# A change to a kernel

A Trainium2 kernel in raw Bass. Each change is traced through the code before it is run; then its result is given, and at the end why.

## The inputs

From the reference program:

~~~python
D_MODEL = 1024
BATCH = 1
SEQ = 1024
DEPTH = 1
RET_HEADS = 4
RET_DK = 128
RET_DV = 256
GLA_HEADS = 4
GLA_DK = 128
GLA_DV = 256
GLA_GATE_RANK = 16
GLA_GATE_NORMALIZER = 16.0
CHUNK = 128
N_BRANCHES = 2
N_EXPERTS = 16
EC_CAPACITY_FACTOR = 2
D_FF = 2816
ROPE_THETA = 10000.0
NORM_EPS = 1e-6
RET_QK = RET_HEADS * RET_DK
RET_V = RET_HEADS * RET_DV
GLA_QK = GLA_HEADS * GLA_DK
GLA_V = GLA_HEADS * GLA_DV
IN_SPLITS = (RET_QK, RET_QK, RET_V, RET_V,
             GLA_QK, GLA_QK, GLA_V, GLA_V, 2 * GLA_GATE_RANK,
             N_BRANCHES * D_MODEL)
D_IN = sum(IN_SPLITS)
kernel_name = 'hybrid_retention_gla_ec_moe_encoder'
_drawn_inputs = setup_inputs
def setup_inputs(seed: int = 0) -> dict:
    key = jax.random.key(seed)
    ks = jax.random.split(key, 24)
    L, D = DEPTH, D_MODEL
    f32 = jnp.float32
    def dense(k, shape, fan_in):
        return jax.random.normal(k, shape, f32) * fan_in ** -0.5
    def gain(k, shape):
        return 1.0 + 0.02 * jax.random.normal(k, shape, f32)
    gamma0 = 1.0 - 2.0 ** (-5.0 - np.arange(RET_HEADS))
    logit0 = jnp.asarray(np.log(gamma0) - np.log1p(-gamma0), f32)
    return {
        'x': jax.random.normal(ks[0], (BATCH, SEQ, D), f32),
        'positions': jnp.broadcast_to(jnp.arange(SEQ, dtype=jnp.int32), (BATCH, SEQ)),
        'norm_mix': gain(ks[1], (L, D)),
        'w_in': dense(ks[2], (L, D, D_IN), D),
        'ret_decay_fwd': logit0 + 0.05 * jax.random.normal(ks[3], (L, RET_HEADS), f32),
        'ret_decay_bwd': logit0 + 0.05 * jax.random.normal(ks[4], (L, RET_HEADS), f32),
        'ret_norm': gain(ks[5], (L, RET_V)),
        'gla_gate_w_fwd': dense(ks[6], (L, GLA_GATE_RANK, GLA_QK), GLA_GATE_RANK),
        'gla_gate_b_fwd': 0.1 * jax.random.normal(ks[7], (L, GLA_QK), f32),
        'gla_gate_w_bwd': dense(ks[8], (L, GLA_GATE_RANK, GLA_QK), GLA_GATE_RANK),
        'gla_gate_b_bwd': 0.1 * jax.random.normal(ks[9], (L, GLA_QK), f32),
        'gla_norm': gain(ks[10], (L, GLA_V)),
        'w_branch_ret': dense(ks[11], (L, RET_V, D), RET_V),
        'w_branch_gla': dense(ks[12], (L, GLA_V, D), GLA_V),
        'w_out': dense(ks[13], (L, D, D), D),
        'norm_ffn': gain(ks[14], (L, D)),
        'w_router': dense(ks[15], (L, D, N_EXPERTS), D),
        'w_gate': dense(ks[16], (L, N_EXPERTS, D, D_FF), D),
        'w_up': dense(ks[17], (L, N_EXPERTS, D, D_FF), D),
        'w_down': dense(ks[18], (L, N_EXPERTS, D_FF, D), D_FF),
        'norm_final': gain(ks[19], (D,)),
    }
def setup_inputs(seed=0):
    import zlib
    import numpy as np
    out = dict(_drawn_inputs(seed))
    spreads = {}
    factors = {'ret_norm': 5.868,
     'gla_gate_b_fwd': 4.179,
     'gla_gate_b_bwd': 4.279,
     'gla_norm': 6.069,
     'norm_ffn': 3.961,
     'norm_final': 2.833}
    for name, (base, spread) in spreads.items():
        noise = np.random.default_rng([zlib.crc32(name.encode()), seed]).standard_normal(out[name].shape)
        drawn = base * np.exp(spread * noise) if base else spread * noise
        out[name] = jnp.asarray(drawn.astype(out[name].dtype))
    for name, factor in factors.items():
        out[name] = (out[name] * factor).astype(out[name].dtype)
    return out
~~~

## The kernel

This version passes the check below. Parts that the changes do not touch are left out, as marked.

~~~python
import itertools
from contextlib import ExitStack
import numpy as np
import concourse.bass as bass
from concourse import mybir
ALU = mybir.AluOpType
ACT = mybir.ActivationFunctionType
F32 = mybir.dt.float32
F32R = mybir.dt.float32r
I32 = mybir.dt.int32
U32 = mybir.dt.uint32
AX_X = mybir.AxisListType.X
P = 128
SEQ = 1024
D = 1024
NT = SEQ // P
KC = D // P
HEADS = 4
# ... lines 19 to 21 left out
EXPERTS = 16
D_FF = 2816
CAPACITY = 2 * SEQ // EXPERTS
# ... lines 25 to 31 left out
C_IDENT, C_AHEAD, C_BEHIND, C_ROW = 0, 128, 256, 384
# ... lines 33 to 53 left out
class Chain:
    def __init__(self, eng, sem):
        self.eng, self.sem, self.base, self.n = eng, sem, 0, 0
    def start(self, base=0):
        self.base, self.n = base, 0
    def mark(self, ins):
        self.n += 1
        ins.then_inc(self.sem, 1)
    def wait(self):
        self.eng.wait_ge(self.sem, self.base + self.n)
    def link(self, ins):
        self.mark(ins)
        self.wait()
# ... lines 67 to 79 left out
def mixer(nc, sems, x_in, x, consts, norm_mix, w_in, decay, ret_norm, positions, gate_w, gate_b, gla_norm, w_branches,
          w_out, norm_ffn, w_router, cst, store, affinity, sums, x_mid, h_mid):
    HD, SLOTS, RAW = 2 * HEADS, 3, 2
    GROUPS = ((0, 1), (1, 2), (2, 4), (4, NT))
    MID_GROUPS = ((0, 2), (2, 4), (4, 6), (6, 7), (7, 8))
    HALF = SEQ // 2
# ... lines 86 to 89 left out
    def middle_of(hd):
# ... lines 91 to 98 left out
        if hd == HEADS - 1:
            low = [("L", 0, 0), ("L", 0, 1)]
# ... lines 101 to 146 left out
    nth_work = {u: n for n, u in enumerate(works)}
# ... lines 148 to 150 left out
    for n, s in enumerate(slot_of):
# ... lines 152 to 154 left out
    nth_lit = {u: n for n, u in enumerate(lit)}
    with ExitStack() as ctx:
        sb = lambda n, s, d=F32: ctx.enter_context(nc.sbuf_tensor(f"m_{n}", s, d))
        sem = lambda n: sems.enter_context(nc.semaphore(f"m_{n}"))
        psum = lambda n, s: ctx.enter_context(nc.psum_tensor(f"m_{n}", s, F32))
        hT = [sb(f"hT{k}", [P, KC, SEQ], F32R) for k in range(2)]
        hT_at = nc.sbuf_base - 8 * KC * SEQ
# ... lines 162 to 165 left out
        lit_sb = sb("lit", [P, 4, HALF])
        stage = sb("stage", [P, 4, HALF])
        stage_at = nc.sbuf_base - 4 * 4 * HALF
# ... lines 169 to 172 left out
        router = sb("router", [P, KC, EXPERTS])
# ... lines 174 to 182 left out
        logit = sb("logit", [P, NT, EXPERTS])
        peak = sb("peak", [P, 3, NT])
        proj = [psum(f"proj{b}", [P, HALF]) for b in range(2)]
        work = [psum(f"work{b}", [P, HALF]) for b in range(2)]
# ... lines 187 to 193 left out
        qk_raw = at("qk_raw", area_at, 0, [P, 2, SEQ])
        swapped_sb = at("swapped", area_at, 0, [P, 4, HALF])
        curve = at("curve", area_at, 2048, [P, 2, SEQ])
        tmp = at("tmp", area_at, 4096, [P, 2, SEQ])
        qd = at("qd", area_at, 6144, [P, 2, SEQ])
        kd = at("kd", area_at, 8192, [P, 2, SEQ])
        qw = at("qw", area_at, 10240, [P, 2, SEQ])
# ... lines 201 to 206 left out
        oT = [at(f"oT{k}", area_at, 16384 + 2048 * k, [P, 2, SEQ], F32R) for k in range(2)]
# ... lines 208 to 211 left out
        pos_i = at("pos_i", area_at, 10240, [P, SEQ], I32)
        merged = at("merged", area_at, 0, [P, KC, SEQ])
        mT = [at(f"mT{k}", area_at, 8192 * k, [P, KC, SEQ], F32R) for k in range(2)]
        gla_sum = at("gla_sum", area_at, 16384, [P, 4, HALF])
# ... lines 216 to 219 left out
        low_rank = store[0:33, :]
        gate_all = (cst[0:33, C_AHEAD:C_AHEAD + HEADS * DK], gate_back[:])
        ident = cst[:, C_IDENT:C_IDENT + P]
# ... lines 223 to 275 left out
        mid_rooted = sem("mid_rooted")
        h_normed = sem("h_normed")
        routed = sem("routed")
        x_stored = sem("x_stored")
        h_stored = [sem(f"h_stored{i}") for i in range(4)]
        stored = [(x_stored, 16 * NT)] + [(s, 16 * (NT // 4)) for s in h_stored]
# ... lines 282 to 287 stand in the diff
            return proj[nth_unit[u] % 2]
        def work_bank(u):
            return work[nth_work[u] % 2]
        def wait_proj(eng, u):
            eng.wait_ge(proj_done, nth_unit[u] + 1)
        def wait_work(eng, u):
            eng.wait_ge(work_done, nth_work[u] + 1)
# ... lines 295 to 298 left out
        def proj_took(ins, u):
            ins.then_inc(proj_taken[nth_unit[u] % 2], 1)
        def work_took(ins, u):
            ins.then_inc(work_taken[nth_work[u] % 2], 1)
        def wait_slot_free(eng, n):
            if freed_by[n] is None:
                if slot_of[n] == SLOTS:
                    for i in range(4):
                        eng.wait_ge(summed[i], 16 * 4 * HD)
                return
            kind, hd, i = blocks[freed_by[n]]
            if kind == "A":
                last = max(k for k, (w, _) in enumerate(qk_order(hd)) if w == i)
# ... lines 312 to 332 left out
        def _(sp):
            w = w_in[0].rearrange("(c p) n -> p c n", p=P)
            def load(n):
# ... lines 336 to 342 left out
                elif kind == "E":
                    src = w_branches[b][0][h * DV:(h + 1) * DV, i * HALF:(i + 1) * HALF
                                           ].rearrange("(c p) n -> p c n", p=P)
                elif kind == "O":
                    c = 1 if hd == 2 else 0
                    src = w_out[0][2 * P * i:2 * P * (i + 1), c * HALF:(c + 1) * HALF
# ... lines 349 to 360 left out
                with nc.allow_non_contiguous_dma(reason="128-byte rows of the gate's low rank"):
                    sp.dma_start(dst, src).then_inc(w_loaded[n % RAW], 16)
            sp.dma_start(cst[:, 0:P], consts[:, 0:P]).then_inc(gain_in, 16)
            with nc.allow_non_contiguous_dma(reason="a column of gains"):
# ... lines 365 to 370 left out
            sp.dma_start(pos_i[:], positions.to_broadcast([P, SEQ])).then_inc(table_in, 16)
            for k in range(2):
                sp.dma_start(lg[:, k, :], decay[k].to_broadcast([P, HEADS])).then_inc(table_in, 16)
            for b, gain in enumerate((ret_norm, gla_norm)):
                sp.dma_start(gains[b][:], gain).then_inc(small_in, 16)
            sp.dma_start(router[:], w_router[0].rearrange("(c p) n -> p c n", p=P)).then_inc(small_in, 16)
            with nc.allow_non_contiguous_dma(reason="a column of gains"):
# ... lines 378 to 386 left out
        def _(pool):
            def add_sum(hd, u):
# ... lines 389 to 391 left out
                dst = sums[hd // HEADS][j, :, half * HALF:(half + 1) * HALF]
                if hd % HEADS:
                    pool.wait_ge(summed[n % 4], 16 * ((n - 16) // 4 + 1))
                    pool.dma_start(dst, stage[:, n % 4], accum_op=ALU.add).then_inc(summed[n % 4], 16)
# ... lines 396 to 405 left out
            for hd in range(HD - 1):
# ... lines 407 to 409 left out
            for j in range(KC):
                if j == 0:
                    pool.wait_ge(keys_weighted, 2 * HEADS)
                if j == 4:
                    wait_work(pool, ("K", HD - 1, 3))
                if j == 6:
                    pool.wait_ge(out_done, NT * HD)
                pool.dma_start(merged[:, j, :], sums[0][j]).then_inc(r_in[j], 16)
            for u in range(16):
                add_sum(HD - 1, u)
            wait_sums(HD - 1)
            wait_proj(pool, ("E", HD - 1, 15))
# ... lines 422 to 433 left out
        def _(act):
            chain = Chain(act, act_chain)
            split = itertools.count()
            def split_high():
# ... lines 438 to 441 left out
                nc.scalar.activation(w_part[s][0][:, 0:width], w_raw[n % RAW][:, 0:width], ACT.Copy).then_inc(w_high, 1)
# ... lines 443 to 506 left out
            def high_of_flip(hd, i):
# ... lines 508 to 510 left out
                nc.scalar.activation(oT[0][:, i // 2, at], lit_sb[:, n % 4], ACT.Copy).then_inc(o_high, 1)
            def take_keys(hd):
                for i in range(2):
# ... lines 514 to 516 left out
                    for k in range(2):
                        ins = nc.scalar.activation(kw[:, 4 * i:4 * i + 4, k, :], src, ACT.Copy,
                                                   scale=cols[:, hd, k:k + 1])
                    work_took(ins, u)
            def read_gate(hd, i):
# ... lines 522 to 525 left out
                ins = nc.scalar.activation(tmp[:, i // 2, (i % 2) * HALF:(i % 2) * HALF + HALF], work_bank(u)[:], ACT.Abs)
# ... lines 527 to 530 left out
                else:
                    ins.then_inc(z_read, 1)
# ... lines 533 to 580 left out
            chain.link(nc.scalar.activation(lt[:, 0], lg[:], ACT.Abs))
            chain.link(nc.scalar.activation(lt[:, 0], lt[:, 0], ACT.Exp, scale=-1.0))
# ... lines 583 to 588 left out
            nc.scalar.activation(dec_ret[:], lt[:, 3], ACT.Exp, scale=float(P))
            for k in range(2):
                nc.scalar.activation(cols[:, :, k], lt[:, 3, k, :], ACT.Exp, scale=cst[:, C_COL + k:C_COL + k + 1])
            for h in range(HEADS):
                for k in range(2):
                    ins = nc.scalar.activation(rows[:, h, k, :], cst[:, C_ROW + k * P:C_ROW + (k + 1) * P], ACT.Exp,
                                               scale=lt[:, 3, k, h:h + 1])
            ins.then_inc(act_tables, 1)
            act.wait_ge(angles_done, 1)
            nc.scalar.activation(curve[:], curve[:], ACT.Sin).then_inc(act_tables, 1)
            for hd in range(HD):
# ... lines 600 to 630 left out
                for u in middle_of(hd):
# ... lines 632 to 635 left out
                    elif u[0] == "L":
                        at = slice(u[2] * HALF, (u[2] + 1) * HALF)
                        wait_proj(act, u)
                        proj_took(nc.scalar.activation(low_rank[0:2 * RANK, at], proj_bank(u)[0:2 * RANK, :], ACT.Copy), u)
                    elif u[0] == "Z":
# ... lines 641 to 643 left out
                if HEADS <= nxt < HD:
                    chain.wait()
                    chain.link(nc.scalar.activation(tmp[:], tmp[:], ACT.Exp, scale=-1.0))
# ... lines 647 to 658 left out
            for u in TAIL:
                if u[0] == "R":
                    light(u)
                else:
                    take_sum(HD - 1, u[2])
                if u == ("E", HD - 1, 0):
                    high_of_flip(HD - 1, 3)
                for _ in range(REFILL.get(u, 0)):
                    split_high()
            def high_of_merged(i):
                act.wait_ge(gated, i + 1)
                at = slice((i % 2) * HALF, (i % 2) * HALF + HALF)
                nc.scalar.activation(mT[0][:, i // 2, at], gla_sum[:, i % 4], ACT.Copy).then_inc(m_high, 1)
# ... lines 672 to 678 left out
            def square_mid(t, c):
# ... lines 680 to 682 left out
                nc.scalar.activation(lit_sb[:, 0], x_t[:, t, c * HALF:(c + 1) * HALF], ACT.Square,
                                     accum_out=stat[:, c, t:t + 1]).then_inc(mid_squared, 1)
            def copy_x(t, c):
# ... lines 686 to 689 left out
                work_took(nc.scalar.activation(xT_sb[:, t % 4, c * HALF:(c + 1) * HALF], work_bank(u)[:], ACT.Copy), u)
# ... lines 691 to 705 left out
                square_mid(t, 0)
            for t in range(NT):
                square_mid(t, 1)
                copy_x(t, 1)
                if t + 2 < NT:
                    copy_x(t + 2, 0)
# ... lines 712 to 723 stand in the diff
            split = itertools.count()
            def split_low():
                n = next(split)
                s, width = slot_of[n], block_width(n)
                dve.wait_ge(w_high, n + 1)
                nc.vector.tensor_tensor(w_part[s][1][:, 0:width], w_raw[n % RAW][:, 0:width],
                                        w_part[s][0][:, 0:width], ALU.subtract).then_inc(w_split, 1)
            def root_of_x(g):
                at = slice(*GROUPS[g])
                dve.wait_ge(x_squared, GROUPS[g][1])
                nc.vector.tensor_scalar(stat[:, 3, at], stat[:, 0, at], 1.0 / D, EPS, ALU.mult, ALU.add
# ... lines 735 to 740 left out
            def h_low_of(t):
                for half in range(2):
# ... lines 743 to 745 left out
                    work_took(nc.vector.tensor_tensor(hT[1][at], work_bank(u)[:].rearrange("p (c n) -> p c n", n=P),
                                                      hT[0][at], ALU.subtract), u)
            def rope_first(w):
# ... lines 749 to 753 left out
                chain.link(nc.vector.tensor_tensor(other, other, curve[:, 1, :], ALU.mult))
                nc.vector.tensor_tensor(dst, dst, other, ALU.add).then_inc(roped, 2)
            def rope(hd, i):
                u = ("A", hd, i)
                w, half = qk_order(hd)[i]
                at = slice(half * HALF, half * HALF + HALF)
# ... lines 760 to 763 left out
                chain.link(nc.vector.tensor_tensor(swapped_sb[:, i, :], swapped_sb[:, i, :], curve[:, 1, at], ALU.mult))
                wait_proj_taken(dve, u)
                nc.vector.tensor_tensor(dst, dst, swapped_sb[:, i, :], ALU.add).then_inc(roped, 1)
            def step_state(hd, i):
                u = ("S", hd, i)
                wait_work(dve, u)
                src, back = work_bank(u), NT - 2 - i
# ... lines 771 to 777 left out
                nc.vector.scalar_tensor_tensor(out=states[:, 0, i, :], in0=states[:, 0, i - 1, :], scalar=d_f,
                                               in1=src[:, 0:DV], op0=ALU.mult, op1=ALU.add)
                work_took(nc.vector.scalar_tensor_tensor(out=states[:, 1, back, :], in0=states[:, 1, back + 1, :],
                                                         scalar=d_b, in1=src[:, DV:2 * DV], op0=ALU.mult,
                                                         op1=ALU.add), u)
            def take_scores(hd, part):
                if is_ret(hd):
                    if part == 0:
                        for i in range(2):
                            u = ("Q", hd, i)
                            wait_work(dve, u)
                            work_took(nc.vector.tensor_tensor(probs_of(hd)[:, 4 * i:4 * i + 4, :],
                                                              work_bank(u)[:].rearrange("p (n i) -> p n i", i=P),
# ... lines 791 to 793 left out
                for i in (2 * part, 2 * part + 1):
                    u = ("Q", hd, i)
                    wait_work(dve, u)
                    src = work_bank(u)[:].rearrange("p (n w i) -> p n w i", n=2, w=2)
                    for k, c in enumerate((C_UPTO, C_AFTER)):
                        mask = cst[:, c:c + P].bitcast(U32).unsqueeze(1).to_broadcast([P, 2, P])
                        ins = nc.vector.copy_predicated(probs_of(hd)[:, 2 * i:2 * i + 2, :], mask, src[:, :, k, :])
                        if k == 0:
                            chain.link(ins)
                    work_took(ins, u)
# ... lines 804 to 807 left out
            def fold_gate(hd, i):
                u = ("Z", hd, i)
# ... lines 810 to 812 left out
                work_took(nc.vector.tensor_scalar(curve[:, i // 2, (i % 2) * HALF:(i % 2) * HALF + HALF], work_bank(u)[:],
                                                  0.0, 1.0 / GATE_NORMALIZER, ALU.min, ALU.mult), u)
            def log_gate(hd):
                dve.wait_ge(decay_logs, hd - HEADS + 1)
                chain.link(nc.vector.scalar_tensor_tensor(out=tmp[:], in0=tmp[:], scalar=-1.0 / GATE_NORMALIZER, in1=curve[:],
                                                          op0=ALU.mult, op1=ALU.add))
            def sum_gate(k):
                one = cst[:, C_ONE:C_ONE + 1].to_broadcast([P, P])
                for n in range(NT):
                    to, of = curve[:, k, n * P:(n + 1) * P], tmp[:, k, n * P:(n + 1) * P]
                    if k:
                        to, of = to[:, ::-1], of[:, ::-1]
                    ins = nc.vector.tensor_tensor_scan(to, one, of, 0.0, ALU.mult, ALU.add)
                chain.mark(ins)
# ... lines 827 to 842 left out
            def weigh_rows(hd):
# ... lines 844 to 846 left out
                for k in range(2):
                    ins = nc.vector.tensor_tensor(qw[:, k, :].rearrange("p (n i) -> p n i", i=P),
                                                  qd[:, 0, :].rearrange("p (n i) -> p n i", i=P),
                                                  rows[:, hd:hd + 1, k, :].to_broadcast([P, NT, P]), ALU.mult)
                ins.then_inc(q_weighted, 1)
            def head_stats(hd):
                for n in range(NT):
# ... lines 854 to 856 left out
                    chain.mark(nc.vector.bn_stats(bn[:, n, :], out[:, n, :]))
# ... lines 858 to 861 left out
                if is_ret(hd):
                    nc.vector.tensor_scalar(small[:, 0, :], mv[:, :, 1], EPS, None, ALU.add).then_inc(squares_done, 1)
# ... lines 864 to 868 left out
            def head_norm(hd):
                dve.wait_ge(rooted, hd + 1)
                inverse_root(nc, chain, small[:, 2, :], small[:, 1, :], small[:, 0, :], small[:, 3, :])
                for n in range(NT):
                    if is_ret(hd):
                        ins = nc.vector.tensor_scalar(o_n[:, n, :], out[:, n, :], mv[:, n, 0:1], small[:, 2, n:n + 1],
                                                      ALU.subtract, ALU.mult)
                    else:
                        ins = nc.vector.tensor_scalar(o_n[:, n, :], out[:, n, :], small[:, 2, n:n + 1], None, ALU.mult)
                    if n % 2:
                        ins.then_inc(out_normed, 1)
# ... lines 880 to 902 left out
            def gate_gla(i):
# ... lines 904 to 911 left out
                nc.vector.tensor_tensor(gla_sum[:, i % 4], gla_sum[:, i % 4], merged[at], ALU.add).then_inc(gated, 1)
# ... lines 913 to 939 left out
            def decay_rates():
# ... lines 941 to 943 left out
                for h in range(HEADS):
                    chain.link(nc.vector.tensor_scalar(dists[:, h, :], cst[:, C_AHEAD:C_AHEAD + P], lt[:, 3, 0, h:h + 1],
                                                       None, ALU.mult))
                    ins = nc.vector.scalar_tensor_tensor(out=dists[:, h, :], in0=cst[:, C_BEHIND:C_BEHIND + P],
                                                         scalar=lt[:, 3, 1, h:h + 1], in1=dists[:, h, :],
                                                         op0=ALU.mult, op1=ALU.add)
                ins.then_inc(tables_done, 1)
            nc.vector.memset(ones[:], 1.0).then_inc(ones_ready, 1)
            dve.wait_ge(gain_in, 32)
            for kc in range(KC):
                ins = nc.vector.tensor_scalar(diag[:, kc, :], ident, mix_gain[:, kc:kc + 1], None, ALU.mult)
            ins.then_inc(diag_done, 1)
# ... lines 956 to 980 left out
            split_low()
            take_turns(first, second)
            split_low()
# ... lines 984 to 992 left out
            for hd in range(HD):
                nxt = hd + 1
                if hd:
                    split_low()
# ... lines 997 to 1001 left out
                split_low()
# ... lines 1003 to 1005 left out
                if not is_ret(hd):
                    for i in range(4):
                        u = ("K", hd, i)
                        wait_work(dve, u)
                        work_took(nc.vector.tensor_copy(kw[:, 2 * i:2 * i + 2].rearrange("p n w d -> p (n w d)"),
                                                        work_bank(u)[:]), u)
                take_scores(hd, 0)
                split_low()
                take_scores(hd, 1)
                split_low()
                if hd:
                    split_low()
                else:
                    dve.wait_ge(small_in, 64)
                    nc.vector.tensor_tensor(router[:], router[:],
                                            ffn_gain[:].unsqueeze(2).to_broadcast([P, KC, EXPERTS]), ALU.mult
                                            ).then_inc(router_ready, 1)
                def after_fill(u):
# ... lines 1024 to 1027 left out
                    if u[0] in "AR" and u[2] % 2 or u == ("L", 0, 1):
                        split_low()
                held = None
                for u in middle_of(hd):
# ... lines 1032 to 1037 left out
                    if u[0] == "Z":
# ... lines 1039 to 1045 left out
                decays = HEADS <= nxt < HD
# ... lines 1047 to 1051 left out
                split_low()
# ... lines 1053 to 1063 left out
            split_low()
            for u in TAIL:
                if u[0] == "R":
                    gate_ret(u[2])
                for _ in range(REFILL.get(u, 0)):
                    split_low()
            for i in range(16):
# ... lines 1071 to 1073 left out
                if i % 2:
                    split_low()
            low_of_merged(15)
            def take_mid(q, i):
                t, c = (4 * q + i, 0) if q < 2 else (i, 1)
                at = (slice(None), t, slice(c * HALF, (c + 1) * HALF))
# ... lines 1080 to 1083 left out
                nc.vector.tensor_tensor(x_t[at], src, x_t[at], ALU.add).then_inc(mid_taken, 1)
            def root_of(g):
# ... lines 1086 to 1088 left out
                chain.link(nc.vector.tensor_tensor(stat[:, 3, at], stat[:, 0, at], stat[:, 1, at], ALU.add))
                nc.vector.tensor_scalar(stat[:, 3, at], stat[:, 3, at], 1.0 / D, EPS, ALU.mult, ALU.add
# ... lines 1091 to 1098 left out
            for _ in range(3):
                split_low()
            for i in range(4):
                take_mid(0, i)
            for _ in range(4):
                split_low()
            for i in range(4):
# ... lines 1106 to 1111 stand in the diff
                for g, (first, end) in enumerate(MID_GROUPS):
                    if end == t + 1:
                        root_of(g)
                        for t2 in range(first, end):
                            if t2 < NT - 1:
                                norm_mid(t2)
            wide = lambda a: a.unsqueeze(2).to_broadcast([P, NT, EXPERTS])
            dve.wait_ge(routed, NT)
            src = proj[0][:, 0:NT * EXPERTS].rearrange("p (t e) -> p t e", e=EXPERTS)
            chain.link(nc.vector.tensor_tensor(logit[:], src, wide(stat[:, 4, :]), ALU.mult))
            chain.link(nc.vector.tensor_reduce(peak[:, 0, :], logit[:], AX_X, ALU.max))
            nc.vector.tensor_tensor(logit[:], logit[:], wide(peak[:, 0, :]), ALU.subtract).then_inc(shifted, 1)
            dve.wait_ge(exped, 1)
            chain.link(nc.vector.tensor_reduce(peak[:, 1, :], logit[:], AX_X, ALU.add))
            chain.link(nc.vector.reciprocal(peak[:, 2, :], peak[:, 1, :]))
# ... lines 1127 to 1129 left out
        def _(pe):
# ... lines 1131 to 1143 left out
            def turn_x(t):
                pe.wait_ge(x_normed, t + 1)
                for half in range(2):
                    dst = begin_work(("N", 0, 2 * t + half))
                    for c in range(4):
                        kc = 4 * half + c
                        last = nc.tensor.transpose(dst[:, c * P:(c + 1) * P], x_sb[:, t, kc * P:(kc + 1) * P], ident)
                    last.then_inc(work_done, 1)
            def project(u, b, half, meanwhile=()):
                w, dst = part(b), begin_proj(u)
                if not meanwhile:
                    product(nc, dst[:], w, hT, lambda a, kc: a[:, kc * P:(kc + 1) * P],
                            lambda a, kc: a[:, kc, half * HALF:(half + 1) * HALF]).then_inc(proj_done, 1)
                    return
                for i, t in enumerate(meanwhile):
                    last = product(nc, dst[:], w, hT, lambda a, kc: a[:, (4 * i + kc) * P:(4 * i + kc + 1) * P],
                                   lambda a, kc: a[:, 4 * i + kc, half * HALF:(half + 1) * HALF], chunks=4,
# ... lines 1161 to 1177 left out
            def project_low(half):
                u = ("L", 0, half)
                w, dst = part(("L", 0, 0)), begin_proj(u)
                product(nc, dst[0:2 * RANK, :], w, hT, lambda a, kc: a[:, kc * 2 * RANK:(kc + 1) * 2 * RANK],
                        lambda a, kc: a[:, kc, half * HALF:(half + 1) * HALF]).then_inc(proj_done, 1)
            def project_v(hd, t):
# ... lines 1184 to 1186 left out
                for kb, w in enumerate((lower, upper)):
# ... lines 1188 to 1190 left out
            def branch(hd, i):
# ... lines 1192 to 1195 left out
                product(nc, dst[:], w, oT, lambda a, kc: a[:, kc * HALF + j * P:kc * HALF + (j + 1) * P],
                        lambda a, kc: a[:, kc, half * HALF:(half + 1) * HALF], chunks=2).then_inc(proj_done, 1)
            def turn_keys(hd, i):
                dst = begin_work(("K", hd, i))
                if is_ret(hd):
                    pe.wait_ge(roped, rope_count(hd, 1, i))
                    for n in range(4):
                        c = 4 * i + n
                        last = nc.tensor.transpose(dst[:, n * P:(n + 1) * P], kd[:, 0, c * P:(c + 1) * P], ident)
                else:
                    pe.wait_ge(keys_weighted, 2 * (hd - HEADS) + 2)
                    for n in range(2):
                        for k in range(2):
                            c = 2 * i + n
                            last = nc.tensor.transpose(dst[:, (2 * n + k) * DK:(2 * n + k + 1) * DK],
                                                       tmp[:, k, c * P:(c + 1) * P], ident)
# ... lines 1212 to 1253 left out
            def turn_gate(hd, i):
# ... lines 1255 to 1259 left out
                nc.tensor.matmul(begin_work(("Z", hd, i))[:], gate_all[k][:, h * DK:(h + 1) * DK],
                                 low_rank[:, half * HALF:(half + 1) * HALF], start=True, stop=True).then_inc(work_done, 1)
# ... lines 1262 to 1336 left out
            for u in TAIL:
                if u[0] == "R":
                    project_lit(u)
                else:
                    branch(HD - 1, u[2])
            for i in range(16):
                project_lit(("G", 0, i))
            def multiply(q, kb, i):
# ... lines 1345 to 1353 left out
                last = product(nc, dst, mT, w, lambda a, kc: a[:, 2 * kb + kc, t * P:(t + 1) * P],
                               lambda a, kc: a[:, kc * HALF:(kc + 1) * HALF], chunks=2, start=kb == 0, stop=kb == 3)
                if q < 2 or kb == 3:
                    last.then_inc(mid_done, 1)
            def turn_mid(t, c):
# ... lines 1359 to 1361 left out
                for n in range(4):
                    kc = 4 * c + n
                    last = nc.tensor.transpose(dst[:, n * P:(n + 1) * P], x_t[:, t, kc * P:(kc + 1) * P], ident)
                last.then_inc(work_done, 1)
            def route(t, c):
# ... lines 1367 to 1371 left out
                for kc in range(4 * c, 4 * c + 4):
                    last = nc.tensor.matmul(proj[0][:, t * EXPERTS:(t + 1) * EXPERTS],
# ... lines 1374 to 1397 left out
            for b in range(2):
                dst = begin_work(("T", 0, b))
                for c in range(4):
                    last = nc.tensor.transpose(dst[0:EXPERTS, c * P:(c + 1) * P], logit[:, 4 * b + c, :], ident)
                last.then_inc(work_done, 1)
    return stored
def experts(nc, sems, mid_stored, affinity, cst, x_mid, h_mid, w_gate, w_up, w_down):
# ... lines 1405 to 1408 left out
    RAW, PARTS, AHEAD = 9, 4, 3
# ... lines 1410 to 1425 left out
    for k, (kind, i, _, _) in enumerate(order):
# ... lines 1427 to 1430 left out
    ROUNDS = CAPACITY // 8
# ... lines 1432 to 1436 left out
    with ExitStack() as ctx:
        sb = lambda n, s, d=F32: ctx.enter_context(nc.sbuf_tensor(f"e_{n}", s, d))
        sem = lambda n: sems.enter_context(nc.semaphore(f"e_{n}"))
        psum = lambda n, s: ctx.enter_context(nc.psum_tensor(f"e_{n}", s, F32))
        raw = [sb(f"raw{s}", [P, SLOT]) for s in range(RAW)]
        part = [[sb(f"part{s}{k}", [P, SLOT], F32R) for k in range(2)] for s in range(PARTS)]
        xg = sb("xg", [P, D])
        xgT = [sb(f"xgT{k}", [P, KC, P], F32R) for k in range(2)]
        silu = sb("silu", [P, D])
# ... lines 1446 to 1455 stand in the diff
        token_now = sb("token_now", [P, 1], U32)
        token_next = sb("token_next", [P, 1], U32)
        idle = sb("idle", [P, 2])
        pool_idle = sb("pool_idle", [P, 2])
        gate_ps = psum("gate_ps", [P, 2, 512])
        up_ps = psum("up_ps", [P, 2, 512])
        y_ps = psum("y_ps", [P, 2, 512])
        turn = [psum(f"turn{b}", [P, 4, P]) for b in range(2)]
# ... lines 1464 to 1479 left out
        chosen = sem("chosen")
        lists_turned = sem("lists_turned")
        lists_taken = sem("lists_taken")
# ... lines 1483 to 1486 left out
        ident = cst[:, C_IDENT:C_IDENT + P]
        block = ctx.enter_context(nc.Block())
        def loop(eng, body):
            with eng.Fori(0, EXPERTS - 1) as e:
                body(e, False)
            body(EXPERTS - 1, True)
# ... lines 1493 to 1520 left out
        def _(pool):
            pool.sem_inc(y_free, 1)
            def carry_wait(at):
                nc.gpsimd.tensor_tensor(pool_idle[:, at:at + 1], cst[:, C_EPS:C_EPS + 1], cst[:, C_EPS:C_EPS + 1],
                                        ALU.add).then_inc(carried, 1)
# ... lines 1526 to 1532 left out
            def body(e, last):
# ... lines 1534 to 1542 left out
                pool.indirect_dma_start(x_mid, bass.IndirectOffsetOnAxis(ap=token_now[:, 0:1], axis=0), y_sb[:], None,
                                        compute_op=ALU.add).then_inc(scattered, 16)
# ... lines 1545 to 1548 left out
        def _(act):
            act.sem_inc(y_taken, 1)
            act.sem_inc(silu_done, 1)
            def split_high(e, k):
# ... lines 1553 to 1555 left out
                nc.scalar.activation(part[k % PARTS][0][:, 0:size(k)], raw[k % RAW][:, 0:size(k)], ACT.Copy
                                     ).then_inc(w_high, 1)
            def x_part(e, u):
                act.wait_ge(x_turned, 2 * e + u + 1)
                nc.scalar.activation(xgT[0][:, 4 * u:4 * u + 4, :], turn[u][:], ACT.Copy).then_inc(x_high, 1)
            for k in range(AHEAD):
# ... lines 1562 to 1564 left out
            def body(e, last):
                for p in range(UNITS):
                    for i in range(TILES):
                        if p == ends["gate", i] + 1:
                            act.wait_ge(unit_done, PARTS + UNITS * e + p)
                            act.wait_ge(act_done, TILES * e + i + 1)
                            nc.scalar.activation(columns(silu, i), bank(gate_ps, i), ACT.Silu).then_inc(silu_done, 1)
                        if p == ends["up", i] + 4:
                            for g in range(GROUPS):
                                n = group_blocks(i, g)
                                act.wait_ge(act_turned, GROUPS * (TILES * e + i) + g + 1)
                                nc.scalar.activation(actT[i % 2][0][:, 4 * g:4 * g + n, :], turn[g][:, 0:n, :],
                                                     ACT.Copy).then_inc(act_high, 1)
# ... lines 1578 to 1580 left out
                    k = p + AHEAD
# ... lines 1582 to 1588 left out
                nc.scalar.activation(y_sb[:].rearrange("p (h n) -> p h n", h=2), y_ps[:], ACT.Copy,
# ... lines 1590 to 1592 left out
        def _(dve):
            chain = Chain(dve, dve_chain)
            dve.sem_inc(act_done, 1)
            def split_low(e, k):
                dve.wait_ge(w_high, UNITS * e + k + 1)
                nc.vector.tensor_tensor(part[k % PARTS][1][:, 0:size(k)], raw[k % RAW][:, 0:size(k)],
                                        part[k % PARTS][0][:, 0:size(k)], ALU.subtract).then_inc(w_split, 1)
            def x_part(e, u):
# ... lines 1601 to 1608 stand in the diff
                chain.link(nc.vector.max(top[:, eight], now[:]))
                chain.mark(nc.vector.max_index(top_at[:, eight], top[:, eight], now[:]))
                if r < ROUNDS - 1:
# ... lines 1612 to 1624 stand in the diff
                for p in range(UNITS):
                    for i in range(TILES):
                        if p == ends["up", i] + 1:
                            dve.wait_ge(unit_done, PARTS + UNITS * e + p)
                            dve.wait_ge(silu_done, 1 + TILES * e + i + 1)
                            nc.vector.tensor_tensor(columns(act_sb, i), columns(silu, i), bank(up_ps, i), ALU.mult
                                                    ).then_inc(act_done, 1)
                        if p == ends["up", i] + 4:
                            for g in range(GROUPS):
                                n = group_blocks(i, g)
                                dve.wait_ge(act_high, GROUPS * (TILES * e + i) + g + 1)
                                nc.vector.tensor_tensor(actT[i % 2][1][:, 4 * g:4 * g + n, :], turn[g][:, 0:n, :],
# ... lines 1637 to 1641 left out
                    k = p + AHEAD
                    if k < UNITS:
                        split_low(e, k)
                    elif not last:
                        split_low(e + 1, k - UNITS)
                    if p == 6:
                        dve.wait_ge(y_free, e + 1)
                        if not last:
                            nc.vector.memset(idle[:, 0:1], 0.0)
                            nc.vector.tensor_copy(token_next[:], token[:, bass.ds(e + 1, 1)]).then_inc(indices_next, 1)
                            dve.wait_ge(indices_next, e + 2)
                        nc.vector.memset(idle[:, 1:2], 0.0)
                        nc.vector.tensor_copy(weight_now[:], weight[:, bass.ds(e, 1)])
                        nc.vector.tensor_copy(token_now[:], token[:, bass.ds(e, 1)]).then_inc(indices_now, 1)
            loop(dve, body)
        @block.tensor
# ... lines 1658 to 1666 stand in the diff
                    for c in range(4):
# ... lines 1668 to 1674 stand in the diff
                if i == 0:
                    pe.wait_ge(x_split, 2 * e + 2)
                else:
                    pe.wait_ge(act_split, GROUPS * (TILES * e + i))
                for g in range(GROUPS):
                    for c in range(group_blocks(i, g)):
                        b = 4 * g + c
                        last = nc.tensor.transpose(turn[g][:, c, :], act_sb[:, b * P:(b + 1) * P], ident)
                    last.then_inc(act_turned, 1)
            def body(e, last):
                for k, (kind, i, c0, n) in enumerate(order):
# ... lines 1686 to 1692 left out
                    if kind == "down":
# ... lines 1694 to 1697 left out
                        for j in range(n):
                            c = c0 + j
                            for xi, wi in ((0, 0), (0, 1), (1, 0)):
                                for half in range(2):
                                    ins = nc.tensor.matmul(
# ... lines 1703 to 1706 left out
                    else:
# ... lines 1708 to 1716 left out
                        for j in range(n):
                            kc = c0 + j
                            for xi, wi in ((0, 0), (0, 1), (1, 0)):
                                for half in range(2):
                                    ins = nc.tensor.matmul(
# ... lines 1722 to 1725 left out
                    ins.then_inc(unit_done, 1)
            loop(pe, body)
def normalize_output(nc, sems, x_in, x_mid, norm_final, cst, out):
    with ExitStack() as ctx:
        sb = lambda n, s, d=F32: ctx.enter_context(nc.sbuf_tensor(f"f_{n}", s, d))
        sem = lambda n: sems.enter_context(nc.semaphore(f"f_{n}"))
# ... lines 1732 to 1742 left out
        with nc.Block() as block:
# ... lines 1744 to 1762 left out
            def _(dve):
                chain = Chain(dve, dve_chain)
                dve.wait_ge(gain_in, 16)
                for t in range(NT):
                    dve.wait_ge(squared, t + 1)
                    nc.vector.tensor_scalar(stat[:, 3, t:t + 1], stat[:, 0, t:t + 1], 1.0 / D, EPS,
                                            ALU.mult, ALU.add).then_inc(meaned, 1)
# ... lines 1770 to 1774 left out
def build_encoder(nc, x, positions, consts, norm_mix, w_in, decay_fwd, decay_bwd, ret_norm, gate_w_fwd, gate_b_fwd,
                  gate_w_bwd, gate_b_bwd, gla_norm, w_branch_ret, w_branch_gla, w_out, norm_ffn, w_router,
                  w_gate, w_up, w_down, norm_final, out):
    dram = lambda n, s: nc.dram_tensor(n, s, F32, kind="Internal").ap()
    sums = (dram("ret_sum", (KC, P, SEQ)), dram("gla_sum", (KC, P, SEQ)))
    x_mid, h_mid = dram("x_mid", (SEQ, D)), dram("h_mid", (SEQ, D))
# ... lines 1781 to 1787 stand in the diff
        experts(nc, sems, stored, affinity, cst, x_mid, h_mid, w_gate, w_up, w_down)
        normalize_output(nc, sems, x_in, x_mid, norm_final, cst, out)
_INS = ["x", "positions", "consts", "norm_mix", "w_in", "ret_decay_fwd", "ret_decay_bwd", "ret_norm", "gla_gate_w_fwd",
        "gla_gate_b_fwd", "gla_gate_w_bwd", "gla_gate_b_bwd", "gla_norm", "w_branch_ret", "w_branch_gla", "w_out",
        "norm_ffn", "w_router", "w_gate", "w_up", "w_down", "norm_final"]
def kernel(**inputs):
# ... lines 1794 to 1804 left out
    out = nc.dram_tensor("out_dram", (1, SEQ, D), F32, kind="ExternalOutput").ap()
# ... lines 1806 to 1808 left out
~~~

## The check

Each version is built for the chip and then run in the instruction-level simulator with its race detector on. The run must end, and the outputs must be finite and agree with the reference within bounds. A version can fail by a data race, a semaphore race, a deadlock, NaN or inf, wrong values, a read of memory that it has not written, or a refusal by the build. The simulator fills memory that was never written with NaN and refuses most reads of bytes that still belong to an earlier tile. The race detector takes semaphore waits and drains, with what follows from them, as order. Queue order serves between TensorE's matmuls and transposes, except in the row-tile case below; on another engine it does not order a compute instruction's write after an earlier compute instruction's read, whatever the distance. It also counts as data races, when nothing orders them, two engines on one PSUM bank and 32-partition quadrant, reads included; two matmuls from different row tiles of one tiling mode into one bank and quadrant; and two Pool instructions in which different Q7 cores both read or both write the same 16 partitions, the cores being counted from each operand's start partition. A wait on an engine's compute instruction covers its earlier compute instructions. Most reads of SBUF or PSUM bytes last written under another tensor's name are refused, padding included.

## Change 1, to the kernel above

~~~diff
--- before.py
+++ after.py
@@ -282,6 +282,7 @@
         shifted = sem("shifted")
         exped = sem("exped")
         softmaxed = sem("softmaxed")
+        affinity_cleared = sem("affinity_cleared")
         dve_chain = sem("dve_chain")
         act_chain = sem("act_chain")
         def proj_bank(u):
@@ -712,12 +713,13 @@
                 for g, (_, end) in enumerate(MID_GROUPS):
                     if end == t + 1:
                         root_mid(g)
+            act.wait_ge(affinity_cleared, 1)
             act.wait_ge(shifted, 1)
             nc.scalar.activation(logit[:], logit[:], ACT.Exp).then_inc(exped, 1)
             for b in range(2):
                 u = ("T", 0, b)
                 wait_work(act, u)
-                nc.scalar.activation(affinity[:, HALF * b:HALF * (b + 1)], work_bank(u)[0:EXPERTS, :], ACT.Copy)
+                nc.scalar.activation(affinity[32 * b:32 * b + EXPERTS, :], work_bank(u)[0:EXPERTS, :], ACT.Copy)
         @block.vector
         def _(dve):
             chain = Chain(dve, dve_chain)
@@ -1106,6 +1108,8 @@
                 take_mid(1, i)
             for _ in range(2):
                 split_low()
+            wait_work(dve, ("Z", HD - 1, 3))
+            nc.vector.memset(affinity, 0.0).then_inc(affinity_cleared, 1)
             dve.wait_ge(row_in, 16)
             for t in range(NT):
                 take_mid(2, t)
@@ -1446,10 +1450,13 @@
         act_sb = sb("act", [P, D])
         actT = [[sb(f"actT{s}{k}", [P, KC, P], F32R) for k in range(2)] for s in range(2)]
         y_sb = sb("y", [P, D])
-        left = [silu[0:EXPERTS, :], act_sb[0:EXPERTS, :]]
-        top = sb("top", [EXPERTS, CAPACITY])
-        top_at = sb("top_at", [EXPERTS, CAPACITY], U32)
-        top_at_f = sb("top_at_f", [EXPERTS, CAPACITY])
+        ROWS, SECOND = 32 + EXPERTS, 32
+        left = [silu[0:ROWS, 0:SEQ // 2], act_sb[0:ROWS, 0:SEQ // 2]]
+        top = sb("top", [ROWS, CAPACITY])
+        top_at = sb("top_at", [ROWS, CAPACITY], U32)
+        pair = sb("pair", [ROWS, 2, CAPACITY])
+        first_wins = sb("first_wins", [P, EXPERTS], U32)
+        token_f = sb("token_f", [P, EXPERTS])
         weight = sb("weight", [P, EXPERTS])
         token = sb("token", [P, EXPERTS], U32)
         weight_now = sb("weight_now", [P, 1])
@@ -1601,8 +1608,6 @@
                 dve.wait_ge(x_high, 2 * e + u + 1)
                 nc.vector.tensor_tensor(xgT[1][:, 4 * u:4 * u + 4, :], turn[u][:], xgT[0][:, 4 * u:4 * u + 4, :],
                                         ALU.subtract).then_inc(x_split, 1)
-            for k in range(AHEAD):
-                split_low(0, k)
             now = affinity
             for r in range(ROUNDS):
                 eight = slice(8 * r, 8 * r + 8)
@@ -1612,13 +1617,22 @@
                     chain.link(nc.vector.match_replace(left[r % 2], top[:, eight], now[:], -1.0))
                     now = left[r % 2]
             chain.wait()
-            nc.vector.tensor_copy(top_at_f[:], top_at[:]).then_inc(chosen, 1)
+            for of, lists in enumerate((top, top_at)):
+                nc.vector.tensor_copy(pair[0:SECOND, of, :], lists[0:SECOND, :])
+                ins = nc.vector.tensor_copy(pair[SECOND:ROWS, of, :], lists[SECOND:ROWS, ::-1])
+            ins.then_inc(chosen, 1)
             dve.wait_ge(lists_turned, 1)
-            chain.link(nc.vector.tensor_copy(weight[:], turn[0][:, 0, 0:EXPERTS]))
-            ins = nc.vector.tensor_copy(token[:], turn[0][:, 1, 0:EXPERTS])
-            ins.then_inc(lists_taken, 1)
+            high, low = turn[0][:, 0, 0:EXPERTS], turn[0][:, 0, SECOND:ROWS]
+            chain.mark(nc.vector.tensor_scalar(token_f[:], turn[0][:, 1, SECOND:ROWS], float(SEQ // 2), None, ALU.add))
+            nc.vector.tensor_copy(weight[:], low)
+            chain.link(nc.vector.tensor_tensor(first_wins[:], high, weight[:], ALU.is_ge))
+            chain.link(nc.vector.copy_predicated(token_f[:], first_wins[:], turn[0][:, 1, 0:EXPERTS]))
+            nc.vector.tensor_copy(token[:], token_f[:]).then_inc(lists_taken, 1)
             dve.wait_ge(lists_taken, 1)
             nc.vector.tensor_copy(token_next[:], token[:, 0:1]).then_inc(indices_next, 1)
+            nc.vector.tensor_tensor(weight[:], weight[:], high, ALU.max).then_inc(lists_taken, 1)
+            for k in range(AHEAD):
+                split_low(0, k)
             for u in range(2):
                 x_part(0, u)
             def body(e, last):
@@ -1658,9 +1672,9 @@
         def _(pe):
             pe.sem_inc(unit_done, PARTS)
             pe.wait_ge(chosen, 1)
-            nc.tensor.transpose(turn[0][:, 0, 0:EXPERTS], top[:], ident[0:EXPERTS, 0:EXPERTS])
-            nc.tensor.transpose(turn[0][:, 1, 0:EXPERTS], top_at_f[:], ident[0:EXPERTS, 0:EXPERTS]
-                                ).then_inc(lists_turned, 1)
+            for of in range(2):
+                last = nc.tensor.transpose(turn[0][:, of, 0:ROWS], pair[:, of, :], ident[0:ROWS, 0:ROWS])
+            last.then_inc(lists_turned, 1)
             def turn_x(e):
                 pe.wait_ge(gathered, 16 * e + 16)
                 for u in range(2):
@@ -1668,7 +1682,7 @@
                         kc = 4 * u + c
                         last = nc.tensor.transpose(turn[u][:, c, :], xg[:, kc * P:(kc + 1) * P], ident)
                     last.then_inc(x_turned, 1)
-            pe.wait_ge(lists_taken, 1)
+            pe.wait_ge(lists_taken, 2)
             turn_x(0)
             def turn_act(e, i):
                 pe.wait_ge(act_done, 1 + TILES * e + i + 1)
@@ -1781,7 +1795,7 @@
     with ExitStack() as sems, nc.sbuf_tensor("cst", [P, N_CONST], F32) as cst, \
             nc.sbuf_tensor("store", [P, SEQ], F32) as store:
         x_in = [sems.enter_context(nc.semaphore(f"x_in{t}")) for t in range(NT)]
-        affinity = store[0:EXPERTS, :]
+        affinity = store[0:32 + EXPERTS, 0:SEQ // 2]
         stored = mixer(nc, sems, x_in, x, consts, norm_mix, w_in, (decay_fwd, decay_bwd), ret_norm, positions,
                        (gate_w_fwd, gate_w_bwd), (gate_b_fwd, gate_b_bwd), gla_norm, (w_branch_ret, w_branch_gla),
                        w_out, norm_ffn, w_router, cst, store, affinity, sums, x_mid, h_mid)
~~~

### Trace

1. Hunks, in order.
 - Mixer semaphores: adds `affinity_cleared`.
 - ACT tail: waits for `affinity_cleared` >= 1, and writes `affinity[32*b : 32*b+16, :]` in place of a column half.
 - DVE: `wait_work(dve, ("Z", HD - 1, 3))`, then a memset of `affinity` that increments `affinity_cleared`.
 - Expert buffers: `left` becomes two [48, 512] views, `top` and `top_at` become [48, 128], and `pair`, `first_wins` and `token_f` are new.
 - DVE head: the three first `split_low` calls are removed.
 - DVE lists: copies into `pair`, then a merge through `token_f`, `weight`, `first_wins` and `token`. A second `lists_taken` increment follows, then the `split_low` calls.
 - PE: two transposes of [48, 128], and the wait on `lists_taken` goes from 1 to 2.
 - Builder: `affinity = store[0:48, 0:512]`.

2. `affinity_cleared`. It has one increment, on the DVE memset, and one wait, for 1, on ACT. The DVE reaches the memset before `take_mid(2, t)`. ACT reaches its wait after its middle loop, so the memset depends on nothing that ACT does after the wait. No cycle arises, and the single increment makes the value unambiguous.

3. Does the memset overwrite live `store` bytes? `low_rank = store[0:33, :]` overlaps rows 0 to 32. Its printed matmul reader is `turn_gate`, which increments `work_done`. `wait_work` waits for `nth_work[u] + 1`, with u the gate unit of head 7, part 3. PE completes matmuls in program order, so the gate matmuls up to that one are finished. ACT's writes of `low_rank` come before those matmuls. The exact order of `works` is left out, but head 7 is the last head and 3 its last gate part. The printed lines show no later reader of `low_rank`. Closed.

4. Are the 48 rows written under the name `store` before the first read? The memset covers rows 0 to 47, columns 0 to 511. ACT then writes rows 0 to 15 for b = 0 and rows 32 to 47 for b = 1, each from `work_bank(u)[0:16, :]`, 512 columns wide. ACT waited for the memset, so write after write is ordered. Rows 16 to 31 stay 0.0. The output starts at partitions 0 and 32, with dim 0 stepping one row. Closed for NaN and for unwritten bytes.

5. Top-k trips. For r = 0, `max` reads [48, 512] and writes `top[:, 0:8]` under `chain.link`. `max_index` is marked, and `match_replace` writes all of `left[0]`, linked. For r = 7 the input is `left[0]` and the output `left[1]`. For r = 15 there is no `match_replace`, and `chain.wait()` covers the last `max_index`. Each half yields 128 sorted values out of 512. The idle rows hold 128 zeros or the indices found for them, which are finite as fp32 and never used. The `left` bytes are written whole before they are read.

6. `pair`. Four copies fill rows 0 to 31 and 32 to 47 for `of` = 0 and 1, so all 48 by 2 by 128 values are written. The second half is read with `::-1`. The source and destination differ, and the inputs were ordered by the `chain.wait()`. `chosen` rides on the last copy, and a wait on a compute instruction covers the engine's earlier compute instructions. PE waits for `chosen` >= 1.

7. Are the transposes legal? The input is [48, 128], the identity [48, 48], and the output [128, 48] inside `turn[0]`, at free offsets 0 and 128 fp32 of one 2 KiB bank. `lists_turned` comes on the last one, and PE completes in order. The DVE reads after `lists_turned` >= 1. Closed.

8. Does the merge select the right set? Position i holds a_i of the first half against b_(127-i) of the second. The larger of each pair over i = 0..127 is the top 128 of the union. Index 0 of the second half becomes 0 + 512. `first_wins` is 1 where a >= b, and then `copy_predicated` replaces the token with the first half's index. The weight becomes max(low, high). Values and tokens agree, so the selection is right if every operand is read after it was written.

9. Orders inside the merge, line by line.
 - `chain.mark(nc.vector.tensor_scalar(token_f[:], ...))` writes `token_f` and increments the chain, with no wait.
 - `nc.vector.tensor_copy(weight[:], low)` writes `weight`. It has no increment.
 - `chain.link(nc.vector.tensor_tensor(first_wins[:], high, weight[:], ALU.is_ge))` reads `weight`. The wait inside `link` is issued after this instruction, not before it.

 Does anything between the copy and the compare order them? The lines are adjacent. No `wait_ge`, no drain and no other instruction stands between. The last DVE wait before them is `dve.wait_ge(lists_turned, 1)`, which precedes the copy. The Trainium skill's VectorE page states that the per-instruction DRAIN does not make a same-engine read-after-write safe, and measured stale values with no semaphore between two consecutive DVE instructions. The removed code linked its `weight` copy; the new one does not.

10. Could a register or quadrant hold close it? The copy reads PSUM from partition 0 and writes SBUF at partition 0. The compare reads `high` in PSUM and `weight` in SBUF at partition 0, and writes at partition 0. The skill's held model needs a change of start quadrant; none is seen here, and the check takes only waits and drains as order. The access stays unordered on every schedule.

11. The rest of the merge. `copy_predicated` reads `first_wins` and writes `token_f` after the `link`, whose wait covers the earlier mark. `token` is written after another `link`. `token_next` follows `wait_ge(lists_taken, 1)`. The in-place max on `weight` comes after the compare was waited for. Each of these instructions has at most one PSUM tensor input. Closed.

12. Hand-off. PE waits for `lists_taken` >= 2 before `turn_x(0)` rewrites `turn[0]`, so the DVE reads of the bank are finished. The two increments come from one engine with a wait between them. The moved `split_low` calls wait for `w_high`, which ACT raises without any need of those calls in the printed lines. No deadlock appears.

13. Space. `pair` adds 1024 bytes per partition, and `first_wins` and `token_f` 64 each, while `top_at_f` gives back 512. The net growth is about 640 bytes; the total cannot be formed from the printed lines.

14. Weighing. Layout, clearing, selection arithmetic and semaphores hold. The one fault is the unordered write and read of `weight` by two neighbouring DVE instructions. It is certain on every run, and the race detector should report it when the experts' lists are merged, ahead of any comparison of outputs. The forecast is a data race.

Verdict before the run: it fails with a data race (chance of passing: 6 in 100).

### Result

The version failed with a data race.

~~~text
RaceCondition: Single-core race (core 0)
READ(e_weight) without proper synchronization with prior op WRITE(e_weight) which is DVE instruction #1020, but this READ is only synchronized with DVE instructions through #1018.
Prior Instruction I-11936 : DVE TensorCopy out=[dt.float32@e_weight_set:[[16, 128], [1, 16]]] in=[dt.float32@e_turn0_set+32:[[512, 128], [1, 16]]] 
Current Instruction I-11937 : DVE TensorTensor out=[dt.uint32@e_first_wins_set:[[16, 128], [1, 16]]] in=[dt.float32@e_turn0_set:[[512, 128], [1, 16]], dt.float32@e_weight_set:[[16, 128], [1, 16]]] op=AluOpType.is_ge  update:S[e_dve_chain]++1
~~~

## Trying a fix

Step 9 found this fault: I-11936, DVE #1020, is the unlinked copy into `weight`, and I-11937 is the `is_ge` read. The DVE's synchronization reaches only #1018. The repair can put a completion wait between them, as the removed code's `chain.link` did; no other printed line repeats the slip.

~~~diff
--- before.py
+++ after.py
@@ -1625,5 +1625,5 @@
             high, low = turn[0][:, 0, 0:EXPERTS], turn[0][:, 0, SECOND:ROWS]
             chain.mark(nc.vector.tensor_scalar(token_f[:], turn[0][:, 1, SECOND:ROWS], float(SEQ // 2), None, ALU.add))
-            nc.vector.tensor_copy(weight[:], low)
+            chain.link(nc.vector.tensor_copy(weight[:], low))
             chain.link(nc.vector.tensor_tensor(first_wins[:], high, weight[:], ALU.is_ge))
             chain.link(nc.vector.copy_predicated(token_f[:], first_wins[:], turn[0][:, 1, 0:EXPERTS]))
~~~

The copy now increments `e_dve_chain`, and its wait precedes the compare, covering the earlier marked `token_f` write too. Only the DVE is awaited, so no cycle arises, and the chain counts itself. `copy_predicated`, the token copy and the in-place max remain behind waits. The remaining risk is a later fault hidden by this stop: the reversed copies, the merged values, or left-out users of `dve_chain` or `weight`. The merge arithmetic holds, so a pass is likely. Chance of passing: 88 in 100.

The patched version passed the check.

The run confirms that the completion wait between the `weight` copy and the compare closes the reported race, and that the simulator found no further fault behind it; the patched version was not run on a chip. The patch cures the fault and keeps the whole change. It gives up only the chance for the compare to start before the copy and the marked `token_f` write have finished. The printed lines show no other place to mend.

## Why change 1 failed

The deciding rule comes from the check, and the Trainium skill's VectorE page agrees: queue order and the per-instruction DRAIN do not make a same-engine read-after-write safe. Before the change no instruction compared against `weight` here, and its copy was wrapped in `chain.link`.

On a chip the harm is unclear; not run. The page measured stale reads between consecutive DVE instructions. Its held-instruction model, however, predicts safety here. The last instruction to read SBUF before the compare copies `lists[SECOND:ROWS, ::-1]`, which starts in quadrant 1, while the compare reads `weight` from quadrant 0. By that model the compare starts only after the copy has finished; the page says that no vendor document describes the model.

The trace in hindsight. Step 9 decided the forecast, and the message names exactly the pair that it found.

Step 10 is false where it says of a change of start quadrant "none is seen here". The last SBUF read before the compare is of `top_at` from partition 32, quadrant 1; the two instructions between read tensors from PSUM only. The compare's `weight` input starts in quadrant 0, so the page's model holds it. The checker's verdict does not depend on that model.

Step 3 rested on the unprinted order of `works` and on unprinted readers of `low_rank`. The pass of the patched version supports steps 2 to 8, 11 and 12 in the simulator.

To carry over. When a change adds VectorE instructions that depend on each other, check that a drain or a completion wait stands between each producer and its reader. The wait may be on the producer or on a later compute instruction of the same engine, which covers it. A `link` around the reader waits too late. Before denying a quadrant hold, find the last instruction that read and the last that wrote the memory in question, even if others stand between.
